# A change to a kernel

A Trainium2 kernel in Tile. Each change is traced through the code before it is run; then its result is given, and at the end why.

## The inputs

From the reference program:

~~~python
D_MODEL = 1024
BATCH = 1
SEQ = 512
DEPTH = 1
DEC_BATCH = 8
DEC_SEQ = 4
PAST_LEN = 2048
PAGE_SIZE = 128
MIX_WIDTH = D_MODEL
HEAD_DIM = 64
N_ATT_HEADS = (MIX_WIDTH // 2) // HEAD_DIM
ATT_WIDTH = N_ATT_HEADS * HEAD_DIM
N_ML_HEADS = 4
ML_WIDTH = MIX_WIDTH - ATT_WIDTH
ML_DK = ML_WIDTH // N_ML_HEADS
ML_DV = ML_DK
DILATED_PATTERNS = ((128, 1), (512, 4), (2048, 16))
MAX_WINDOW = 2048
ROPE_THETA = 10000.0
D_FF = 256 * ((8 * D_MODEL // 3 + 255) // 256)
ML_CHUNK = 128
NORM_EPS = 1e-6
IN_WIDTH = 3 * ATT_WIDTH + 4 * ML_WIDTH + 2 * N_ML_HEADS
kernel_name = "hymba_dilated_swa_mlstm_macaron_step"
_drawn_inputs = setup_inputs
def setup_inputs(seed: int = 0) -> dict:
    key = jax.random.key(seed)
    ks = jax.random.split(key, 24)
    f32 = jnp.float32
    def nrm(k, shape, scale):
        return jax.random.normal(k, shape, f32) * scale
    def gain(k, shape):
        return 1.0 + 0.02 * jax.random.normal(k, shape, f32)
    win_buf = min(MAX_WINDOW, PAST_LEN)
    return {
        'x_prompt': nrm(ks[0], (BATCH, SEQ, D_MODEL), 1.0),
        'x_sample': nrm(ks[1], (DEC_BATCH, DEC_SEQ, D_MODEL), 1.0),
        'cache_k_win': nrm(ks[2], (DEPTH, DEC_BATCH, win_buf, N_ATT_HEADS, HEAD_DIM), 1.0),
        'cache_v_win': nrm(ks[3], (DEPTH, DEC_BATCH, win_buf, N_ATT_HEADS, HEAD_DIM), 1.0),
        'state_C': nrm(ks[4], (DEPTH, DEC_BATCH, N_ML_HEADS, ML_DK, ML_DV), 0.3),
        'state_n': nrm(ks[5], (DEPTH, DEC_BATCH, N_ML_HEADS, ML_DK), 0.3),
        'state_m': jax.random.uniform(ks[6], (DEPTH, DEC_BATCH, N_ML_HEADS), f32, 0.0, 4.0),
        'ffn1_norm': gain(ks[7], (DEPTH, D_MODEL)),
        'ffn1_w_gate': nrm(ks[8], (DEPTH, D_MODEL, D_FF), D_MODEL ** -0.5),
        'ffn1_w_up': nrm(ks[9], (DEPTH, D_MODEL, D_FF), D_MODEL ** -0.5),
        'ffn1_w_down': nrm(ks[10], (DEPTH, D_FF, D_MODEL), D_FF ** -0.5),
        'mix_norm': gain(ks[11], (DEPTH, D_MODEL)),
        'w_in': nrm(ks[12], (DEPTH, D_MODEL, IN_WIDTH), D_MODEL ** -0.5),
        'q_norm': gain(ks[13], (DEPTH, HEAD_DIM)),
        'k_norm': gain(ks[14], (DEPTH, HEAD_DIM)),
        'b_igate': nrm(ks[15], (DEPTH, N_ML_HEADS), 0.1),
        'b_fgate': jnp.linspace(3.0, 6.0, N_ML_HEADS, dtype=f32)[None, :] + nrm(ks[16], (DEPTH, N_ML_HEADS), 0.1),
        'ml_out_norm': gain(ks[17], (DEPTH, N_ML_HEADS, ML_DV)),
        'w_out': nrm(ks[18], (DEPTH, MIX_WIDTH, D_MODEL), MIX_WIDTH ** -0.5),
        'ffn2_norm': gain(ks[19], (DEPTH, D_MODEL)),
        'ffn2_w_gate': nrm(ks[20], (DEPTH, D_MODEL, D_FF), D_MODEL ** -0.5),
        'ffn2_w_up': nrm(ks[21], (DEPTH, D_MODEL, D_FF), D_MODEL ** -0.5),
        'ffn2_w_down': nrm(ks[22], (DEPTH, D_FF, D_MODEL), D_FF ** -0.5),
    }
def setup_inputs(seed=0):
    import zlib
    import numpy as np
    out = dict(_drawn_inputs(seed))
    spreads = {}
    factors = {'ffn1_norm': 3.079,
     'q_norm': 26.935,
     'k_norm': 8.515,
     'b_igate': 8.0,
     'ml_out_norm': 25.181,
     'ffn2_norm': 7.66}
    for name, (base, spread) in spreads.items():
        noise = np.random.default_rng([zlib.crc32(name.encode()), seed]).standard_normal(out[name].shape)
        drawn = base * np.exp(spread * noise) if base else spread * noise
        out[name] = __import__('jax').numpy.asarray(drawn.astype(out[name].dtype))
    for name, factor in factors.items():
        out[name] = (out[name] * factor).astype(out[name].dtype)
    return out
~~~

## The kernel

This version passes the check below. Parts that the changes do not touch are left out, as marked.

~~~python
from collections import deque
from contextlib import ExitStack
import concourse.bass as bass
import concourse.tile as tile
from concourse import mybir
from concourse._compat import with_exitstack
F32 = mybir.dt.float32
F32R = mybir.dt.float32r
AF = mybir.ActivationFunctionType
OP = mybir.AluOpType
AX = mybir.AxisListType
PSUM = bass.MemoryType.PSUM
DRAM = bass.MemoryType.DRAM
P = 128
D = 1024
S = 512
B = 8
T = 4
NS = B * T
N = S + NS
HN = N // 2
KD = D // P
# ... lines 23 to 26 left out
PAST = 2048
# ... lines 28 to 33 left out
CH = S // P
FAR = 6
NK = P + T
G = B * NH
V1 = P + 1
HB = B // 2
KS = float(P) ** -0.5
NT2 = 61
SCORE_AHEAD = 1.5
SCORE_PRIO = 1
# ... lines 44 to 51 stand in the diff
        self.threads = []
        self.free = {"mm": [0.0] * 2, "aux": [0.0] * 4}
        self.port = deque(maxlen=8)
    def spawn(self, gen, prio=5, at=0.0, aux=0, cond=None):
        self.threads.append([prio, len(self.threads), at, aux, cond, gen])
        self.threads.sort(key=lambda h: h[0])
    def avail(self, kind, n):
        return n <= len(self.free[kind])
    def take(self, kind, n):
        self.free[kind].sort()
        for _ in range(n):
            self.t = max(self.t, self.free[kind].pop(0))
    def done(self, *tiles, kind="aux"):
        for p in tiles:
            self.free[kind].append(self.used[p.tensor.name][0] + 0.2)
    def runnable(self, h):
        if h[2] > self.t or (h[4] is not None and not h[4]()):
# ... lines 69 to 79 left out
    def poll(self):
        again = True
        while again:
            again = False
            for h in list(self.threads):
                if h in self.threads and self.runnable(h):
                    self.resume(h)
                    again = True
                    break
# ... lines 89 to 95 stand in the diff
            self.poll()
            if not cond():
                self.idle()
    def finish(self):
        self.poll()
        while self.threads:
            self.idle()
    def tensor_engine(self, at, cost):
        while self.busy and self.busy[0][1] < at - 3.4:
            self.busy.popleft()
        load = sum(b - max(a, at - 3.4) for a, b in self.busy)
        if load < 1.0:
            self.warm = False
        elif load > 3.0:
            self.warm = True
        end = at + cost * (1 if self.warm else 2)
        if self.busy and at - self.busy[-1][1] < 0.02:
            self.busy[-1][1] = end
        else:
            self.busy.append([at, end])
        return end, end
    def R(self, *aps):
        return max(self.ready.get(a.tensor.name, (0.0, ""))[0] for a in aps) + 0.2
    def U(self, *aps):
        return max(self.used.get(a.tensor.name, (0.0, ""))[0] for a in aps) + 0.2
    def after(self, seen, aps, eng):
        t = 0.0
        for a in aps:
            end, by = seen.get(a.tensor.name, (0.0, eng))
            if by == eng == "dma" and seen is self.used:
# ... lines 126 to 128 left out
    def issue(self, eng, cost, outs, ins, port=False):
        at = max(self.after(self.ready, ins, eng), self.after(self.used, outs, eng))
        if eng == "pe":
            self.t, end = self.tensor_engine(max(self.t, at), cost)
        elif eng == "dma":
            self.clock["hw"] = max(self.clock["hw"], at, self.t) + (0.65 if size(outs[0]) < 1024 else 0.47)
            end = self.clock[eng] = max(self.clock[eng], self.clock["hw"] + 0.65) + cost
            end += 0.77
        else:
            at = max(self.clock[eng], at, self.t)
            if port and eng == "dve":
                for a, b in self.port:
                    at = b if a <= at < b else at
            end = self.clock[eng] = at + cost
            if port and eng == "pool":
                self.port.append((at, end))
        for a in outs:
            self.ready[a.tensor.name] = (end, eng)
        for a in list(ins) + list(outs):
            if end >= self.used.get(a.tensor.name, (0.0, ""))[0]:
                self.used[a.tensor.name] = (end, eng)
def size(ap):
    n = 1
    for x in ap.shape[1:]:
        n *= x
    return n
class Engine:
    def __init__(self, order, name, raw):
        self.order, self.name, self.raw = order, name, raw
    def cost(self, op, out, ins, kw):
        n = max([size(out)] + [size(a) for a in ins])
# ... lines 160 to 166 stand in the diff
            if func in TABLES and TABLES[func] != self.order.table:
                self.order.table = TABLES[func]
                extra = 1.3
            extra += 0.19 if "accum_out" in kw else 0.0
            return extra + (0.18 if op == "copy" else 0.26) + n * 0.75e-3
        if self.name == "pool":
            return 0.1 + n * (2.3e-3 if op == "tensor_tensor" else 1.0e-3 if op == "memset" else 3.4e-3)
        if op == "reciprocal":
# ... lines 175 to 180 left out
    def __getattr__(self, op):
        fn = getattr(self.raw, op)
        def call(*args, **kw):
            if op == "activation":
                func = args[2]
                if TABLES.get(func) == 1 and self.order.table != 1:
                    self.raw.preload_act_table_set("natural_log_exp_and_others")
# ... lines 188 to 191 left out
            outs = [kw[k] for k in ("out", "accum_out") if k in kw]
            if "out" not in kw:
                outs.append(aps.pop(0))
            ins = aps + [v for k, v in kw.items() if isinstance(v, bass.AP) and k not in ("out", "accum_out")]
            c = self.cost(op, kw.get("out", args[0] if args else None), ins, kw)
            if op == "dma_start" and self.name == "pool":
                self.order.issue("pool", 1.0, [], ins)
                self.order.issue("dma", 0.1, outs, ins)
            else:
                port = op != "memset" and (len(ins) > 1 or op in ("tensor_scalar", "tensor_copy")) and all(
                    a.space == bass.MemoryType.SB for a in ins)
                self.order.issue(self.name, c, outs, ins, port)
# ... lines 204 to 206 left out
def hybrid_layer_kernel(ctx: ExitStack, tc: tile.TileContext, I: dict, C: dict, O: list):
    nc = tc.nc
    (y_prompt, y_sample, k_win_p, v_win_p, k_new_s, v_new_s, C_p, n_p, m_p, C_s, n_s, m_s) = O
    I = {k: (v[0] if v.shape[0] == 1 else v) for k, v in I.items()}
    gp = ctx.enter_context(tc.tile_pool(name="glob", bufs=1))
    wp = ctx.enter_context(tc.tile_pool(name="weights", bufs=1))
    pmm = ctx.enter_context(tc.tile_pool(name="pmm", bufs=2, space=PSUM))
    pax = ctx.enter_context(tc.tile_pool(name="pax", bufs=4, space=PSUM))
    dram = ctx.enter_context(tc.tile_pool(name="scratch", bufs=1, space=DRAM))
    ctx.enter_context(tc.manual_schedule())
    od = Order()
    act, dve, pool = Engine(od, "act", nc.scalar), Engine(od, "dve", nc.vector), Engine(od, "pool", nc.gpsimd)
    dma = Engine(od, "dma", nc.sync)
    dma2 = pool
    R, U, done = od.R, od.U, od.done
    def halves(ap):
        return ap.rearrange("p (a b) -> p a b", a=2)
    def aux():
        return pax.tile([P, 512], F32, name="aux", tag="aux")
    def bc(ap, axis, n):
        a = ap.unsqueeze(axis)
        shape = list(a.shape)
        shape[axis] = n
        return a.broadcast_to(shape)
    def t2(name, shape=(P, N), dt=F32):
        return gp.tile(list(shape), dt, name=name, tag="t2", bufs=NT2)
    def small(name, shape, bufs=1):
        return gp.tile(list(shape), F32, name=name, tag=name, bufs=bufs)
    def mm(out, lhsT, rhs, start=True, stop=True, beside=False, **kw):
        nc.tensor.matmul(out, lhsT, rhs, start=start, stop=stop, **kw)
        n = size(rhs)
        od.issue("pe", 0.05 if beside else n / (2180.0 if rhs.dtype == F32R else 595.0), [out], [lhsT, rhs])
    def tr(out, in_, idn):
        nc.tensor.transpose(out, in_, idn)
        od.issue("pe", 0.107, [out], [in_])
    def copy(out, in_):
# ... lines 243 to 255 stand in the diff
    dve.memset(epsc, EPS)
    xT = [None] * KD
    class Norm:
        def __init__(self, g0):
            self.g0 = g0
            self.x = [None] * KD
            self.begun = self.n = 0
            self.rows = False
            self.rb = None
        def add(self, m):
            x = xT[m]
            yield R(x) - 0.3
            g = gcol[:, self.g0 + m:self.g0 + m + 1]
            xh, xl = t2("xh", dt=F32R), t2("xl", dt=F32R)
            first = self.begun == 0
            self.begun += 1
            act.activation(xh, x, AF.Copy, scale=g)
            if self.rows:
                yield R(xh) - 0.3
                dve.scalar_tensor_tensor(xl, x, g, xh.bitcast(F32), op0=OP.mult, op1=OP.subtract)
                self.x[m] = (xh, xl)
                return
            sq = t2("sq")
            act.activation(sq, x, AF.Square)
            yield R(xh) - 0.3
            dve.scalar_tensor_tensor(xl, x, g, xh.bitcast(F32), op0=OP.mult, op1=OP.subtract)
            self.x[m] = (xh, xl)
            if first:
                self.acc = sq
            else:
                yield R(sq) - 0.3
                dve.tensor_tensor(self.acc, self.acc, sq, op=OP.add)
            self.n += 1
            if self.n == KD:
                od.spawn(self.finish(), 1, R(self.acc) - 0.2, 2)
        def finish(self):
            ms = aux(), aux()
            y, t = t2("rb"), t2("nt")
            for h in range(2):
                h_ = slice(h * HN, (h + 1) * HN)
                mm(ms[h][:, :HN], onesd, self.acc[:, h_])
                act.activation(t[:, h_], ms[h][:, :HN], AF.Ln, bias=epsc)
                act.activation(y[:, h_], t[:, h_], AF.Exp, scale=-0.5)
                act.activation(t[:, h_], y[:, h_], AF.Square)
            for h in range(2):
                h_ = slice(h * HN, (h + 1) * HN)
                dve.scalar_tensor_tensor(t[:, h_], ms[h][:, :HN], EPS, t[:, h_], op0=OP.add, op1=OP.mult)
                dve.tensor_scalar(t[:, h_], t[:, h_], -0.5, 1.5, op0=OP.mult, op1=OP.add)
                dve.tensor_tensor(y[:, h_], y[:, h_], t[:, h_], op=OP.mult)
            done(*ms)
            self.rb = y
            yield 0.0
        def xs(self, k):
            return self.x[k]
    class FastNorm(Norm):
# ... lines 311 to 336 stand in the diff
            for b in range(CH):
                dve.tensor_scalar(dg[:, b * P:(b + 1) * P], ident, y[:, b:b + 1], float(D), op0=OP.mult, op1=OP.mult)
            dve.tensor_scalar(ds, ident[0:NS, 0:NS], y[0:NS, CH:CH + 1], float(D), op0=OP.mult, op1=OP.mult)
            yield R(dg, ds) - 0.2, 2
            pa, pb_ = aux(), aux()
            for b in range(CH):
                mm(pa[:, b * P:(b + 1) * P], onesd, dg[:, b * P:(b + 1) * P])
            mm(pb_[:, 0:NS], onesd[0:NS], ds)
            r = t2("rb")
            copy(r[:, 0:S], pa)
            copy(r[:, S:N], pb_[:, 0:NS])
            done(pa, pb_)
            self.rb = r
            od.spawn(self.operands(), 2, R(r) - 0.2, 0, lambda: self.x[KD - 1] is not None)
        def finish(self):
            yield from super().finish()
            od.spawn(self.operands(), 2, R(self.rb) - 0.2)
        def half(self, h, j):
            o = t2("xn", (P, 2, HN))
            h_ = slice(h * HN, (h + 1) * HN)
            for i in range(2):
                m = 2 * j + i
                dve.scalar_tensor_tensor(o[:, i], xT[m][:, h_], gcol[:, self.g0 + m:self.g0 + m + 1], self.rb[:, h_],
                                         op0=OP.mult, op1=OP.mult)
            return o
        def split(self, name, j, t):
            hi, lo = t2("oh", (P, 2, HN), F32R), t2("ol", (P, 2, HN), F32R)
            yield R(t) - 0.3
            act.copy(hi, t)
            yield R(hi) - 0.3
            dve.tensor_tensor(lo, t, hi.bitcast(F32), op=OP.subtract)
            self.ops[(name, j)] = (hi, lo)
        def operands(self):
            left = [self.half(0, j) for j in range(2)]
            for j in range(2):
                yield from self.split("b11", j, left[j])
            right = [self.half(1, j) for j in range(2)]
            ts = []
            for j in range(2):
                t = t2("xd", (P, 2, HN))
                dve.tensor_tensor(t, right[j], left[j], op=OP.subtract)
                yield from self.split("t1", j, t)
                ts.append(t)
            low = []
            for j in range(2):
                low.append(self.half(1, 2 + j))
                dve.tensor_tensor(ts[j], low[j], ts[j], op=OP.subtract)
# ... lines 384 to 386 left out
            for j in range(2):
                dve.tensor_tensor(right[j], low[j], right[j], op=OP.subtract)
                yield from self.split("t3", j, right[j])
            left = []
            for j in range(2):
                left.append(self.half(0, 2 + j))
                yield from self.split("b21", j, left[j])
            for j in range(2):
                dve.tensor_tensor(ts[j], left[j], ts[j], op=OP.subtract)
                yield from self.split("t4", j, ts[j])
        def op(self, name, k):
            o = self.ops.get((name, k // 2))
            return o and (o[0][:, k % 2], o[1][:, k % 2])
    x_d = dram.tile([KD, P, N], F32, name="x_d")
    def spill():
        yield 0, 0, lambda: n2.n == KD
        for m in range(KD):
            yield R(xT[m]) - 0.3
            dma.dma_start(x_d[m], xT[m])
            xT[m] = None
            yield od.t + 1.0
    def reload():
        yield 0, 0, lambda: at[0] >= first_out - 1
        for m in range(KD):
            x = t2("x")
            dma.dma_start(x, x_d[m])
            xT[m] = x
            yield od.t + 1.0
    def rsqrt(y, v, t):
        act.activation(t, v, AF.Ln)
        act.activation(y, t, AF.Exp, scale=-0.5)
        act.activation(t, y, AF.Square)
        yield R(t) - 0.3
        dve.tensor_tensor(t, t, v, op=OP.mult)
        dve.tensor_scalar(t, t, -0.5, 1.5, op0=OP.mult, op1=OP.add)
        dve.tensor_tensor(y, y, t, op=OP.mult)
    class Raw:
        def __init__(self, w, r0, nk, cols, *more):
            self.w, self.cols = w, cols
            self.parts = [(r0, nk)] + list(more)
# ... lines 427 to 439 stand in the diff
                    dma.dma_start(self.t[:, k0:k0 + nk, :n * P], rows[:, c0:c0 + n * P].rearrange("(k p) c -> p k c", p=P))
                else:
                    for i, c in enumerate(self.cols):
# ... lines 443 to 467 stand in the diff
            self.left, self.t = 1, None
        def load(self):
            self.t = wp.tile([P, 8, 256], F32, name="wraw", tag="wraw", bufs=3)
            for i, w in enumerate(self.ws):
                rows = w[self.r0:self.r0 + 4 * P, self.c0:self.c0 + 2 * P]
                dma.dma_start(self.t[:, 4 * i:4 * i + 4], rows.rearrange("(k p) c -> p k c", p=P))
    class Fast:
        steps = (("b11", "a"), ("t1", "c"), ("t2", "a"), ("b22", "c"), ("t3", "a"), ("b21", "b"), ("t4", "a"))
# ... lines 476 to 478 left out
        def split(self, n):
            def wtile(name, dt):
                return wp.tile([P, 8, P], dt, name=name, tag="wsp", bufs=8)
# ... lines 482 to 486 left out
            if n == 0:
                src = a11
            elif n == 1:
                src = self.s = wtile("ws", F32)
                dve.tensor_tensor(src, a21, a22, op=OP.add)
            elif n == 2:
                src = self.s
                dve.tensor_tensor(src, src, a11, op=OP.subtract)
            elif n == 3:
                src = self.s
                dve.tensor_tensor(src, a12, src, op=OP.subtract)
            elif n == 4:
                src = a21
                dve.tensor_tensor(src, a11, src, op=OP.subtract)
            else:
                src = a12 if n == 5 else a22
            yield R(src) - 0.3
            hi, lo = wtile("whi", F32R), wtile("wlo", F32R)
            act.copy(hi, src)
            yield R(hi) - 0.3
            dve.tensor_tensor(lo, src, hi.bitcast(F32), op=OP.subtract)
            if n == 4:
                self.top.left = 0
            if n == 6:
                self.low.left = 0
            self.w[n] = (hi, lo)
    at, unit, used = [0], [0], [0]
    def run(jobs):
        raws = []
        pos, n = [], 0
        for j in jobs:
            for r in (j.top, j.low) if isinstance(j, Fast) else (j.raw,):
                if r and r not in raws:
                    raws.append(r)
            pos.append(n)
            n += 7 if isinstance(j, Fast) else 2
        def loader():
            for n, r in enumerate(raws):
                if n >= 3:
                    old = raws[n - 3]
                    yield 0, 0, lambda: old.left == 0
                    yield U(old.t)
                if r.t is None:
                    r.load()
            yield 0
        def splitter():
            for n, j in enumerate(jobs):
                if isinstance(j, Fast):
                    for s in range(7):
                        raw = j.low if s else j.top
                        yield 0, 0, lambda: unit[0] >= pos[n] + s - (3 if s == 1 else 2) and raw.t is not None
                        yield from j.split(s)
                else:
                    ahead = 3 if n and isinstance(jobs[n - 1], Fast) else 4
                    yield 0, 0, lambda: unit[0] >= pos[n] - ahead and (j.raw is None or j.raw.t is not None)
                    if j.raw:
                        yield R(j.raw.t) - 0.3
                    yield from j.split()
        od.spawn(loader(), 0)
        od.spawn(splitter(), 1)
        od.poll()
        def slot():
            od.need(lambda: od.avail("mm", 1))
            od.take("mm", 1)
            ps = pmm.tile([P, 2, 512], F32, name="mm", tag="mm")
# ... lines 552 to 560 stand in the diff
                    for h in hs:
                        mm(ps[:, h, :HN], w[:, k, :], x[:, h * HN:(h + 1) * HN],
                           start=j.start and k == 0 and a == 0, stop=j.stop and k == j.nk - 1 and a == 2)
                od.poll()
        def finish(j, ps):
            if j.stop:
                od.spawn(j.after(ps[:, :, :HN], ps), 0)
                od.poll()
        kept = [None]
        def fast(j, more):
            bank = {"a": kept[0] or slot()}
            for n, (name, b) in enumerate(j.steps):
                unit[0] += n > 0
                od.need(lambda: j.w[n] is not None)
                hi, lo = j.w[n]
                if n == 1:
                    od.need(lambda: sum(f <= od.t for f in od.free["aux"]) >= 2)
# ... lines 578 to 581 left out
                for i in range(2):
                    ps = bank[b][i] if b == "c" else bank[b][:, i]
                    for k in range(4):
                        od.need(lambda: j.op(name, k) is not None)
                        xh, xl = j.op(name, k)
                        for a, (w, x) in enumerate(((hi, xh), (hi, xl), (lo, xh))):
                            mm(ps[:, :HN], w[:, 4 * i + k, :], x, start=n in (0, 1, 5) and k == 0 and a == 0,
                               stop=k == 3 and a == 2, skip_group_check=True)
                        od.poll()
                od.spawn(j.post(n, bank, more), 0)
# ... lines 592 to 606 stand in the diff
                fast(j, isinstance(jobs[i + 3], Fast))
                continue
            if j.start:
                ps = slot()
            if j is jobs[-1]:
                for h in range(2):
                    products(j, ps, range(j.nk), (h,))
                    od.spawn(last_half(h, ps[:, h, :HN]), 0)
                    od.poll()
                continue
            products(j, ps, range(j.nk))
            finish(j, ps)
    def ffn_jobs(pre, get_norm, after):
        wg, wu, wd = I[pre + "_w_gate"], I[pre + "_w_up"], I[pre + "_w_down"]
        jobs = []
        for f0, f1 in zip(PARTS, PARTS[1:]):
# ... lines 623 to 625 left out
            def gate(f, zg=zg):
                def post(ps, full):
                    z = t2("zg")
                    yield 0, 0, lambda: get_norm().rb is not None
                    dve.tensor_tensor(halves(z), ps, halves(get_norm().rb), op=OP.mult)
                    done(full, kind="mm")
                    yield R(z) - 0.5
                    act.activation(z, z, AF.Silu)
                    zg[f] = z
                return post
            def hidden(f, z, hs=hs):
                yield R(z) - 0.3
                hh, hl = t2("hh", dt=F32R), t2("hl", dt=F32R)
                act.copy(hh, z)
                yield R(hh) - 0.3
                dve.tensor_tensor(hl, z, hh.bitcast(F32), op=OP.subtract)
                hs[f] = (hh, hl)
            def up(f, zg=zg, hidden=hidden):
                def post(ps, full):
                    z = t2("zu")
                    yield 0, 0, lambda: zg[f] is not None
                    dve.tensor_tensor(halves(z), ps, halves(get_norm().rb), op=OP.mult)
                    done(full, kind="mm")
# ... lines 649 to 652 left out
            def both(f, hidden=hidden):
                q, h, left = {}, [None, None], [2, 2]
# ... lines 655 to 667 left out
                def post(n, bank, more):
# ... lines 669 to 672 left out
                    elif n == 1:
                        t = keep("p5")
                        for i in range(2):
                            yield R(c[i]) - 0.3
                            act.copy(t[:, i], c[i][:, :HN])
                    elif n == 2:
                        yield R(a) - 0.3
                        act.copy(keep("p6"), a[:, :, :HN])
# ... lines 681 to 694 left out
                    elif n == 5:
# ... lines 696 to 699 left out
                        if not more:
                            done(b, kind="mm")
                        yield R(z) - 0.3
                        yield from gated(0, 0, z)
                    else:
# ... lines 705 to 707 left out
                        done(a, kind="mm")
                return post
            xs = lambda k: get_norm().x[k]
            op = lambda name, k: get_norm().op(name, k)
            for f in range(0, nf, 2):
                c0 = (f0 + f) * P
                if f0 + f >= PLAIN:
                    jobs.append(Fast(Halves((wg, wu), 0, c0), Halves((wg, wu), 4 * P, c0), op, both(f)))
                    continue
                cols = [c0, c0 + P]
                ru = Raw(wu, 0, 8, cols)
                if jobs or f0 or f:
# ... lines 720 to 726 stand in the diff
                    dve.scalar_tensor_tensor(halves(xT[m]), ps, 0.5, halves(xT[m]), op0=OP.mult, op1=OP.add)
                    done(full, kind="mm")
                    if last:
                        yield from after(m)
                    yield 0
                return post
            for m in range(0, KD, 2):
                r = Raw(wd, f0 * P, nf, [m * P, (m + 1) * P])
                for c in range(2):
                    jobs.append(Job(r, c, lambda k, hs=hs: hs[k], down(m + c)))
        return jobs
    n1, n2, n3 = FastNorm(0), Norm(8), FastNorm(16)
# ... lines 739 to 758 stand in the diff
        pg_ = aux()
# ... lines 760 to 783 stand in the diff
    def const(name, shape):
        t = small("c_" + name, shape)
        loads.append((t, C[name]))
        return t
    loads = []
    graw = small("graw", (P, KD, 8))
    loads.append((graw, w_in[:, 3584:3592].rearrange("(k p) c -> p k c", p=P)))
    grow = small("grow", (32, P))
    pool.memset(grow, 0.0)
    for i, n in enumerate(("mix_norm", "ffn2_norm")):
        loads.append((grow[8 * i + 8:8 * i + 16], I[n].rearrange("(m p) -> m p", p=P)))
    loads.append((grow[24:28], I["ml_out_norm"]))
    for i, n in enumerate(("q_norm", "k_norm")):
        g = I[n]
        r_ = [grow[28 + 2 * i + a:29 + 2 * i + a].rearrange("o (e d) -> o e d", e=2) for a in range(2)]
        loads.append((r_[0], sub(g, 0, [[0, 1], [0, 2], [1, HD]])))
        loads.append((r_[1][:, :, 0:32], sub(g, 32, [[0, 1], [0, 2], [1, 32]])))
        loads.append((r_[1][:, :, 32:64], sub(g, 0, [[0, 1], [0, 2], [1, 32]])))
# ... lines 802 to 807 left out
    bi, bf, m0 = small("bi", (NM, 1)), small("bf", (NM, 1)), small("m0", (NM, B))
    loads.append((bi, I["b_igate"].rearrange("(h o) -> h o", o=1)))
    loads.append((bf, I["b_fgate"].rearrange("(h o) -> h o", o=1)))
    loads.append((m0, I["state_m"].rearrange("b h -> h b")))
    ones_r = small("ones_r", (NM, P))
    nrow = small("nrow", (B * NM, P))
    loads.append((nrow, I["state_n"].rearrange("b h d -> (b h) d")))
    n0, nS, nP = small("n0", (P, B, NM)), small("nS", (P, B, NM)), small("nP", (P, NM))
    cols = small("cols", (P, CH + 1, 3, 32))
    big = {}
    def masks_in():
        yield 0, 0, lambda: at[0] >= last_fast + 2
        a = wp.tile([P, 8, P], F32, name="ca", tag="wsp", bufs=8).rearrange("p k c -> p (k c)")
        b = wp.tile([P, 4 * P + NK + 2 * FAR * 32], F32, name="cb", tag="wsp", bufs=8)
        n = 0
        for t, names in ((a, (("maskA", S), ("bmask", 2 * NS), ("caus", P), ("ones", NS))), (b, (("maskR", 4 * P + NK),))):
            n = 0
            for name, w in names:
                big[name] = t[:, n:n + w]
                dma.dma_start(big[name], C[name])
# ... lines 828 to 858 left out
    def rope(dst, g, i, last):
        zs, sqs = [None] * 2, [None] * 2
        def scales():
            yield 0, 0, lambda: rb() is not None
            if not rb2:
                rb2.append(t2("rb2", (64, N)))
                act.activation(rb2[0], rb()[0:64], AF.Square)
            yield R(rb2[0], *sqs) - 0.2, 2
            v, y, t = t2("rv", (64, N)), t2("ry", (64, N)), t2("rw", (64, N))
            mss = aux(), aux()
            for h, ms in enumerate(mss):
                h_ = slice(h * HN, (h + 1) * HN)
                for e in range(2):
                    mm(ms[32 * e:32 * e + 32, :HN], big["ones"], sqs[e][:, h_], beside=e > 0, tile_position=(0, 32 * e))
                dve.tensor_tensor(v[:, h_], ms[0:64, :HN], rb2[0][:, h_], op=OP.mult)
            done(*mss)
            yield R(v) - 0.3
            act.activation(t, v, AF.Ln, bias=epsc[0:64])
            act.activation(y, t, AF.Exp, scale=-0.5)
            act.activation(t, y, AF.Square)
            yield R(y) - 0.3
            dve.tensor_tensor(y, y, rb()[0:64], op=OP.mult)
            yield R(t) - 0.3
            dve.scalar_tensor_tensor(t, v, EPS, t, op0=OP.add, op1=OP.mult)
            dve.tensor_scalar(t, t, -0.5, 1.5, op0=OP.mult, op1=OP.add)
            dve.tensor_tensor(y, y, t, op=OP.mult)
            yield R(y)
            n = 2 * i + g
            for e in range(2):
                dma.dma_start(y_d[n, 2 * e:2 * e + 2], y[32 * e:32 * e + 2])
            ys = t2("rs"), t2("rs")
            for e in range(2):
                for d in range(2):
                    dma.dma_start(ys[e][64 * d:64 * d + 64], sub(y_d, (4 * n + 2 * e + d) * N, [[0, 64], [1, N]]))
            for e in range(2):
                yield R(zs[e], ys[e]) - 0.3
                q = t2("rq")
                dve.tensor_tensor(q, zs[e], ys[e], op=OP.mult)
                dst[2 * g + e] = q
            od.spawn(last(g), 2, R(*dst[2 * g:2 * g + 2]))
        def half(e):
            def post(ps, full):
                yield 0, 0, lambda: i in tabs
                raw, r, z, sq = t2("rz"), t2("rr"), t2("rz2"), t2("rs")
# ... lines 903 to 986 left out
    def far_scores():
        order = [(b, i) for b in range(B) for i in range(FAR)]
        ks, qs = {}, {}
# ... lines 990 to 1025 left out
    def near_scores():
# ... lines 1027 to 1036 left out
        for g in range(2):
            kts = []
            ks = [load_cache(kc, 4 * g + b4, FAR) for b4 in range(2)]
# ... lines 1040 to 1093 left out
        done(full, kind="mm")
# ... lines 1095 to 1099 left out
        act.activation(y, y, AF.Exp, scale=-1.0)
# ... lines 1101 to 1167 left out
    def attn_pair(j, po, qbs):
        for qb in qbs:
            nk = qb + 1
# ... lines 1171 to 1184 left out
            for e in range(2):
                act.activation(s2[e][:, 0:w], s2[e][:, 0:w], AF.Exp, bias=mx[:, e:e + 1], scale=0.125,
                               accum_out=dn[:, e:e + 1])
# ... lines 1188 to 1225 left out
    def sample_soft(g, out):
# ... lines 1227 to 1237 left out
        sa = t2("scA", (P, S))
# ... lines 1239 to 1245 left out
        dve.tensor_reduce(nm, mx, axis=AX.X, op=OP.max)
# ... lines 1247 to 1249 left out
        act.activation(sa, sa, AF.Exp, bias=nm, scale=0.125, accum_out=dn[:, 0:1])
# ... lines 1251 to 1269 left out
    def sample_att():
# ... lines 1271 to 1277 left out
        for g in range(2):
# ... lines 1279 to 1284 left out
            pa_, pb_, dn = o[0]
# ... lines 1286 to 1394 left out
    def ml_head(h):
# ... lines 1396 to 1429 left out
        ss = small("ss", (P, CH + 1), 2)
# ... lines 1431 to 1494 left out
        for i, c0 in enumerate(C0):
# ... lines 1496 to 1501 left out
            for b in range(HB):
                at_ = S + T * (HB * i + b) + T - 1
# ... lines 1504 to 1560 left out
    jobs.append(Job(None, 0, mxs, gates, split=gate_split))
# ... lines 1562 to 1583 left out
    def store(m):
        yield R(xT[m]), 2
        pa, pb_ = aux(), aux()
# ... lines 1587 to 1627 left out
def constants():
# ... lines 1629 to 1633 left out
    pos = np.concatenate([np.arange(S), PAST + np.tile(np.arange(T), B)]).astype(f)
# ... lines 1635 to 1676 left out
def kernel(**inputs):
# ... lines 1678 to 1684 left out
    for name in _INS:
        a = _np.ascontiguousarray(inputs[name])
        arrays[f"in_{name}_dram"] = a
        ins[name] = nc.dram_tensor(f"in_{name}_dram", a.shape, _mybir.dt.from_np(a.dtype), kind="ExternalInput").ap()
# ... lines 1689 to 1691 left out
    for i, (shape, dtype) in enumerate(_OUTS):
        dt = _mybir.dt.from_np(_np.dtype(dtype))
        outs.append(nc.dram_tensor(f"out_{i}_dram", shape, dt, kind="ExternalOutput").ap())
# ... lines 1695 to 1698 left out
~~~

## The check

Each version is built for the chip and then run in the instruction-level simulator with its race detector on. The run must end, and the outputs must be finite and agree with the reference within bounds. A version can fail by a data race, a semaphore race, a deadlock, NaN or inf, wrong values, a read of memory that it has not written, or a refusal by the build. The simulator fills memory that was never written with NaN and refuses most reads of bytes that still belong to an earlier tile. Tile gives a tile its slot at its first write; tiles of one tag take their slots in the order in which the code first writes them, while other ready work may be reordered; a deadlock over slots is found when the kernel is built.

## Change 1, to the kernel above

~~~diff
--- before.py
+++ after.py
@@ -44,8 +44,9 @@
 TABLES = {AF.Silu: 0, AF.Exp: 1, AF.Ln: 1}
 class Order:
     def __init__(self):
-        self.t = 0.0
-        self.clock = {"act": 0.0, "dve": 0.0, "pool": 0.0, "dma": 0.0, "hw": 0.0}
+        self.t = 0.8
+        self.clock = {"act": 3.1, "dve": 0.8, "pool": 0.8, "dma": 0.0, "hw": 0.0}
+        self.filler = None
         self.busy, self.warm = deque(), False
         self.ready, self.used = {}, {}
         self.table = None
@@ -89,7 +90,9 @@
     def idle(self):
         later = [h[2] for h in self.threads if h[2] > self.t] + [f for f in self.free["aux"] if f > self.t]
         assert later, "nothing left to wait for"
-        self.t = min(later)
+        while self.filler and self.t < min(later) - 0.15:
+            self.filler()
+        self.t = max(self.t, min(later))
         self.poll()
     def need(self, cond):
         while not cond():
@@ -160,7 +163,7 @@
         sbuf = all(a.space == bass.MemoryType.SB for a in [out] + ins)
         if self.name == "dma":
             b = 4 * size(out) * out.shape[0]
-            return max(0.1, b / (3.6e5 if self.order.t > 15.0 else 2.7e5))
+            return max(0.1, b / (3.6e5 if self.order.t > 15.0 else 3.2e5))
         if self.name == "act":
             func = kw.get("func")
             extra = 0.0
@@ -243,13 +246,17 @@
         (act.copy if od.clock["act"] <= od.clock["dve"] + 0.1 else dve.tensor_copy)(out, in_)
     def sub(ap, offset, dims):
         return bass.AP(tensor=ap.tensor, offset=ap.offset + offset, ap=dims)
+    xsm = I["x_sample"].flatten_outer_dims()
     ident = small("ident", (P, P))
-    dma.dma_start(ident, C["ident"])
+    gcol = small("gcol", (P, 32))
+    grow1 = small("grow1", (KD, P))
+    xst = [t2("xst", (NS, 512)) for _ in range(2)]
+    for n, (t, a) in enumerate([(ident, C["ident"]), (grow1, I["ffn1_norm"].rearrange("(m p) -> m p", p=P))]
+                               + [(xst[c], xsm[:, c * 512:(c + 1) * 512]) for c in range(2)]):
+        nc.scalar.dma_start(t, a)
+        od.ready[t.tensor.name] = (2.4 + 0.5 * n, "dma")
     nc.scalar.preload_act_table_set("natural_log_exp_and_others")
     od.table = 1
-    gcol = small("gcol", (P, 32))
-    grow1 = small("grow1", (KD, P))
-    dma.dma_start(grow1, I["ffn1_norm"].rearrange("(m p) -> m p", p=P))
     onesd = small("onesd", (P, P))
     dve.memset(onesd, 1.0 / D)
     epsc = small("epsc", (P, 1))
@@ -311,26 +318,28 @@
         def __init__(self, g0):
             super().__init__(g0)
             self.ops = {}
-        def from_rows(self, blocks):
+        def from_rows(self, blocks, last):
             self.rows = True
-            ssa, ssd = small("ssa", (P, 2, 2)), small("ssd", (P, 3, 2))
+            sums = {e: small("ss" + e, (P, CH + 1, 4)) for e in ("act", "dve")}
+            for t in sums.values():
+                pool.memset(t, 0.0)
+            work = [(R(x) - 0.2, x[:, b], P, b, c) for c, x in enumerate(blocks) for b in range(CH)]
+            work += [(R(x) - 0.2, x, NS, CH, c) for c, x in enumerate(last)]
+            for at_, x, n, b, c in work:
+                yield at_, 0, lambda: min(od.clock[e] for e in sums) < od.t + 0.15
+                e = min(sums, key=od.clock.get)
+                o = sums[e][0:n, b, c:c + 1]
+                j = t2("sj", (P, size(x)))[0:n]
+                if e == "act":
+                    act.activation(j, x, AF.Square, accum_out=o)
+                else:
+                    dve.tensor_tensor_reduce(out=j, in0=x, in1=x, scale=1.0, scalar=0.0, op0=OP.mult, op1=OP.add,
+                                             accum_out=o)
+            od.spawn(self.scales(*sums.values()), 0, R(*sums.values()) - 0.2)
+        def scales(self, sa, sd):
             v, y, t = (small(n, (P, CH + 1)) for n in ("rsv", "rsy", "rst"))
-            pool.memset(ssd, 1.0)
-            for c in range(2):
-                xb, xs_ = blocks[c]
-                for b, x in enumerate(xb + [xs_]):
-                    yield R(x) - 0.2
-                    n = NS if b == CH else P
-                    j = t2("sj", (P, 512))
-                    if b < 2:
-                        act.activation(j[0:n], x, AF.Square, accum_out=ssa[:, b, c:c + 1])
-                    else:
-                        dve.tensor_tensor_reduce(out=j[0:n], in0=x, in1=x, scale=1.0, scalar=0.0, op0=OP.mult,
-                                                 op1=OP.add, accum_out=ssd[0:n, b - 2, c:c + 1])
-            od.spawn(self.scales(ssa, ssd, v, y, t), 0, R(ssa, ssd) - 0.2)
-        def scales(self, ssa, ssd, v, y, t):
-            dve.tensor_tensor(v[:, 0:2], ssa[:, :, 0], ssa[:, :, 1], op=OP.add)
-            dve.tensor_tensor(v[:, 2:5], ssd[:, :, 0], ssd[:, :, 1], op=OP.add)
+            dve.tensor_tensor(sa, sa, sd, op=OP.add)
+            dve.tensor_reduce(out=v, in_=sa, axis=AX.X, op=OP.add)
             dve.tensor_scalar(v, v, 1.0 / D, EPS, op0=OP.mult, op1=OP.add)
             yield from rsqrt(y, v, t)
             dg, ds = t2("dg", (P, S)), t2("ds", (NS, NS))
@@ -427,13 +436,14 @@
             self.nk = sum(n for _, n in self.parts)
             self.left = len(cols)
             self.t = None
+            self.pieces = [(0, self.nk)]
         def load(self):
             self.t = wp.tile([P, 8, 256], F32, name="wraw", tag="wraw", bufs=3)
             self.load_cols()
         def load_cols(self):
             c0, n = self.cols[0], len(self.cols)
             together = all(c == c0 + i * P for i, c in enumerate(self.cols))
-            k0 = 0
+            k0, self.at = 0, []
             for r0, nk in self.parts:
                 rows = self.w[r0:r0 + nk * P]
                 if together:
@@ -443,25 +453,30 @@
                         dma.dma_start(self.t[:, k0:k0 + nk, i * P:(i + 1) * P],
                                       rows[:, c:c + P].rearrange("(k p) c -> p k c", p=P))
                 k0 += nk
+                self.at.append(R(self.t) - 0.2)
+            if len(self.at) > len(self.pieces):
+                self.at = self.at[-1:]
     class Job:
         def __init__(self, raw, c, xs, after, start=True, stop=True, split=None):
             self.raw, self.c, self.xs, self.after = raw, c, xs, after
             self.start, self.stop, self.custom = start, stop, split
             self.nk = raw.nk if raw else KD
-            self.w = None
+            self.w, self.wk = None, 0
         def split(self):
             hi = wp.tile([P, 8, P], F32R, name="whi", tag="wsp", bufs=8)
             lo = wp.tile([P, 8, P], F32R, name="wlo", tag="wsp", bufs=8)
-            nk = self.nk
             if self.custom:
                 self.custom(hi, lo)
-            else:
-                src = self.raw.t[:, :nk, self.c * P:(self.c + 1) * P]
-                act.copy(hi[:, :nk], src)
+                self.w, self.wk = (hi, lo), self.nk
+                return
+            for t, (a, b) in zip(self.raw.at, self.raw.pieces):
+                src = self.raw.t[:, a:b, self.c * P:(self.c + 1) * P]
+                yield t - 0.1
+                act.copy(hi[:, a:b], src)
                 yield R(hi) - 0.3
-                dve.tensor_tensor(lo[:, :nk], src, hi[:, :nk].bitcast(F32), op=OP.subtract)
-                self.raw.left -= 1
-            self.w = (hi, lo)
+                dve.tensor_tensor(lo[:, a:b], src, hi[:, a:b].bitcast(F32), op=OP.subtract)
+                self.w, self.wk = (hi, lo), b
+            self.raw.left -= 1
     class Halves:
         def __init__(self, ws, r0, c0):
             self.ws, self.r0, self.c0 = ws, r0, c0
@@ -552,9 +567,9 @@
             od.poll()
             return ps
         def products(j, ps, ks, hs=(0, 1)):
-            od.need(lambda: j.w is not None)
-            hi, lo = j.w
             for k in ks:
+                od.need(lambda: j.wk > k)
+                hi, lo = j.w
                 od.need(lambda: j.xs(k) is not None)
                 xh, xl = j.xs(k)
                 for a, (w, x) in enumerate(((hi, xh), (hi, xl), (lo, xh))):
@@ -592,15 +607,19 @@
                 od.poll()
             kept[0] = bank["b"] if more else None
         first = [(j, slot()) for j in jobs[:2]]
-        for ks in (range(0, 4), range(4, 8)):
-            for i, (j, ps) in enumerate(first):
-                for k in ks:
-                    products(j, ps, (k,))
-                    used[0] = max(used[0], k + 1)
-                    od.poll()
-                if 7 in ks:
-                    finish(j, ps)
-                    at[0], unit[0] = i + 1, pos[i + 1]
+        def filler():
+            mm(first[1][1][:, 1, 3 * P:4 * P - 64], onesd, onesd[:, 0:64], skip_group_check=True)
+        od.filler = filler
+        for i, ks in ((0, (0, 1)), (0, (2, 3)), (1, (0, 1, 2, 3)), (0, (4, 5)), (1, (4, 5)), (0, (6, 7)), (1, (6, 7))):
+            j, ps = first[i]
+            for k in ks:
+                products(j, ps, (k,))
+                used[0] = max(used[0], k + 1)
+                od.poll()
+            if 7 in ks:
+                finish(j, ps)
+                at[0], unit[0] = i + 1, pos[i + 1]
+        od.filler = None
         for i, j in enumerate(jobs[2:]):
             at[0], unit[0] = i + 2, pos[i + 2]
             if isinstance(j, Fast):
@@ -720,7 +739,9 @@
                     rg = [Raw(wg, 0, 8, cols)] * 2
                     jobs += [Job(rg[i], i, xs, gate(f + i)) for i in range(2)]
                 else:
-                    jobs += [Job(Raw(wg, 0, 8, [cols[i]]), 0, xs, gate(f + i)) for i in range(2)]
+                    rg = Raw(wg, 0, 4, cols[:1], (4 * P, 4)), Raw(wg, 0, 8, cols[1:])
+                    rg[0].pieces = [(0, 4), (4, 8)]
+                    jobs += [Job(rg[i], 0, xs, gate(f + i)) for i in range(2)]
                 jobs += [Job(ru, i, xs, up(f + i)) for i in range(2)]
             def down(m, last=f1 == NF):
                 def post(ps, full):
@@ -739,20 +760,13 @@
     jobs = ffn_jobs("ffn1", lambda: n1, n2.add)
     last_fast = max(n for n, j in enumerate(jobs) if isinstance(j, Fast))
     xp4 = I["x_prompt"].rearrange("(b p) d -> p b d", p=P)
-    xsm = I["x_sample"].flatten_outer_dims()
     xin = []
-    for c in range(2):
-        xs_ = t2("xst", (NS, 512))
-        blocks = []
-        for b in range(CH):
-            xb = t2("xt", (P, 512))
-            dma.dma_start(xb, xp4[:, b, c * 512:(c + 1) * 512])
-            blocks.append(xb)
-        dma.dma_start(xs_, xsm[:, c * 512:(c + 1) * 512])
-        xin.append((blocks, xs_))
-        if c == 0:
-            jobs[0].raw.load()
-            jobs[1].raw.load()
+    for c in range(4):
+        xb = wp.tile([P, CH, 256], F32, name="xt", tag="wsp", bufs=8)
+        dma.dma_start(xb, xp4[:, :, c * 256:(c + 1) * 256])
+        xin.append(xb)
+        if c < 2:
+            jobs[c].raw.load()
     jobs[2].raw.load()
     def start():
         yield R(grow1), 1
@@ -760,24 +774,23 @@
         tr(pg_[:, 0:KD], grow1, ident[0:KD, 0:KD])
         dve.tensor_copy(gcol[:, 0:KD], pg_[:, 0:KD])
         done(pg_)
-        for c in range(2):
-            blocks, xs_ = xin[c]
-            for m in range(4):
-                x = t2("x")
-                yield R(xs_, *blocks), 2, lambda: 4 * c + m < used[0] + 4
-                pa, pb_ = aux(), aux()
-                for b in range(CH):
-                    tr(pa[:, b * P:(b + 1) * P], blocks[b][:, m * P:(m + 1) * P], ident)
-                tr(pb_[:, 0:NS], xs_[:, m * P:(m + 1) * P], ident[0:NS, 0:NS])
-                yield R(pb_) - 0.3
-                copy(x[:, 0:S], pa)
-                copy(x[:, S:N], pb_[:, 0:NS])
-                xT[4 * c + m] = x
-                done(pa, pb_)
-                od.spawn(n1.add(4 * c + m), 0)
+        for m in range(KD):
+            blocks, xs_ = xin[m // 2], xst[m // 4]
+            x = t2("x")
+            yield R(xs_, blocks), 2, lambda: m < used[0] + 4
+            pa, pb_ = aux(), aux()
+            for b in range(CH):
+                tr(pa[:, b * P:(b + 1) * P], blocks[:, b, m % 2 * P:(m % 2 + 1) * P], ident)
+            tr(pb_[:, 0:NS], xs_[:, m % 4 * P:(m % 4 + 1) * P], ident[0:NS, 0:NS])
+            yield R(pb_) - 0.3
+            copy(x[:, 0:S], pa)
+            copy(x[:, S:N], pb_[:, 0:NS])
+            xT[m] = x
+            done(pa, pb_)
+            od.spawn(n1.add(m), 0)
         yield 0
     od.spawn(start(), 1)
-    od.spawn(n1.from_rows(xin), 2)
+    od.spawn(n1.from_rows(xin, xst), 2)
     rb = lambda: n2.rb
     w_in, w_out = I["w_in"], I["w_out"]
     mxs = n2.xs
~~~

### Trace

1. What each hunk alters.
 - `Order.__init__`: start clocks, new `filler`. `idle`: may call it. DMA cost constant.
 - Head loads: `ident`, `grow1` and two `xst` (tag t2) go by `nc.scalar.dma_start`.
 - `from_rows`/`scales`: tiles `ssact`, `ssdve` [128,5,4] replace `ssa`, `ssd`; `sj` takes `size(x)` columns.
 - `Raw`/`Job.split`: `pieces`, `at`, `wk`; split by pieces.
 - `products` waits on `j.wk > k`.
 - First-two-jobs loop: new order, plus `filler`, a matmul into bank 1 of the second mm slot, columns 384 to 447.
 - First gate: `Raw(wg, 0, 4, cols[:1], (4 * P, 4))`.
 - `xin`: four [128,4,256] tiles in tag wsp (bufs 8). `start`: one loop over m.

2. Clocks. `t`, `clock` and `ready` steer the order in which code is emitted, and in places the engine (`copy`, `from_rows`) and the number of fillers. Data ordering on the chip comes from Tile's dependencies, so an optimistic `od.ready[...] = 2.4 + 0.5 * n` cannot let a read pass its DMA. The scalar queue may issue DMAs, and the four loads fill tiles whose readers come later in code.

3. Row sums. Who writes each byte of `sums`? `pool.memset(t, 0.0)` covers both whole tiles. Blocks write b = 0..3, c = 0..3; samples write rows 0..31, b = 4, c = 0..1. Each (b, c) goes to exactly one of the two tiles. `sa + sd` is [128,5,4]; the reduce over X gives [128,5], the shape of `v`. Rows 32..127 of column 4 become 0, then EPS, so Ln is finite. The prompt's 1024 columns are 4 x 256 and the sample's 2 x 512. Values match the old sums.

4. Operands of the squares. `x[:, b]` is [128,256] and `j` is [128,256]; a sample is [32,512] and `j` is a [128,512] tile cut to 32 rows. Both tensor inputs are SBUF and start at partition 0, so there is no quadrant mismatch.

5. Raw pieces. `rg[0]`: parts (0,4) and (512,4), so nk = 8, `k0` runs 0 then 4, and `at` has two entries for pieces (0,4),(4,8). Other raws keep one piece; more parts leave `self.at[-1:]`, the latest, so `zip` yields one pass over all nk. The splitter's `yield R(j.raw.t) - 0.3` precedes it. After piece one `wk` is 4, so k = 0..3 may run; k = 4 needs `wk` 8. The custom path sets `wk` to `self.nk`, 8 for a job without raw. No matmul is emitted ahead of the writes to its k range.

6. Slots of wsp. Each `xt` holds 4*256*4 = 4096 bytes, equal to [128,8,128] fp32. Four xt plus hi/lo of jobs 0 and 1 make eight. Job 2's pair must displace xt tiles. Could `act.copy(hi)` be emitted before the last square or transpose of xt0, which would deadlock the act queue? The splitter waits for raw2, last in the DMA order: with 512 KiB at 1.64 µs, the modelled ends are about xt0 4.3, raw0 6.0, xt1 7.6, raw1 9.3, xt2 10.9, xt3 12.5, raw2 15.8. Transposes of m = 0..3 need no `used`, and the squares of xt0 and xt1 wake at about 4.3 and 7.6. Roughly 8 µs remain for eight squares of about half a microsecond over two engines. Job 3 waits for `unit` 2, after job 0's last matmul, when job 0's own hi/lo are being released too. No cycle shows.

7. Transposes. `xin[m // 2]`, columns `m % 2 * P`: m = 0 takes xt0 0..127, m = 3 takes xt1 128..255, m = 7 takes xt3 128..255. Samples use `xst[m // 4]`, `m % 4 * P`: m = 7 gives 384..511. The gate `m < used[0] + 4` lets m = 4 start after k = 0 and m = 7 after k = 3, before job 0 needs k = 4. No wait cycle.

8. Loop order. Job 0 runs (0,1),(2,3),(4,5),(6,7); job 1 runs 0..3, (4,5), (6,7). Each has k ascending, start at 0, stop at 7, and `finish` once. The two jobs use separate bank pairs.

9. The filler. Shape: out [128,64], lhsT `onesd` [128,128], rhs [128,64], all fp32, written first by `dve.memset(onesd, 1.0 / D)`. Products touch columns 0..271, so no data overlaps. But `start` defaults to True: by the Trainium skill's PSUM page, a `first_mm` matmul clears the written bits of the whole 2 KiB bank on its quadrants. If a filler ran between job 1's k = 3 and k = 4, the h = 1 half would overwrite its partial sum, giving wrong finite values. `skip_group_check=True` would silence the group check.

10. Does it run there? Fillers are emitted only from `idle`, from a failed `need`. In job 1's k = 0..3 the operands were already used by job 0 and `wk` becomes 8 in one piece, so once k = 0 passes nothing is lacking. The remaining points are `xs(4)` to `xs(7)` in job 0. Modelled: job 0 begins near 7.3 and each k costs six matmuls of 0.125, 0.75 µs; k = 2,3 wait for xt1's chain and end near 12. Job 1's four take 3 µs, plus interleaved transposes, to about 15.5 or later. xt2 is in by about 11, its transposes run by about 12.3, copy and `xh` take some 1.3 µs, so `xs(4)` is set near 13.5 and `xs(5)` near 14. xt3 lands at 12.5; m = 6, 7 are split by about 16, while `xs(6)` is asked for after another 3 µs. A colder array only delays the PE and adds slack.

11. So the estimate puts all fillers before job 1's k = 0, whose `start` clears the bits anyway. After the loop `od.filler = None` precedes any further `need`, and `finish` only polls, so no filler lands on a bank being read. Some cost lines are left out, so this rests on about 1.5 µs of modelled slack.

12. Weighing. Row sums, pieces, indices and slots close. The riskiest new access is the filler's `mm(first[1][1][:, 1, 3 * P:4 * P - 64], ...)`; `od.need(lambda: j.xs(k) is not None)` being already true at k = 4..7 keeps it out of the open group. The forecast is a pass; wrong values from a cleared bank is the main alternative, with a slot deadlock behind it.

Verdict before the run: it passes the check (chance of passing: 69 in 100).

### Result

The version deadlocked.

~~~text
DeadlockException: Deadlock detected!
Tile wlo_298 (needed by I-325, InstTensorTensor from kernel.py::191) is waiting for a slot of tag 'wsp' of pool 'weights' (bufs=8); all of that tag's slots are held by whi_171, whi_229, whi_297, wlo_172, wlo_230, xt_91, xt_95, xt_97.
Tile wraw_438 (needed by I-439, InstDMACopy from kernel.py::191) is waiting for a slot of tag 'wraw' (without tag= or offset=, a tile's tag is its name) of pool 'weights' (bufs=3); all of that tag's slots are held by wraw_238, wraw_281, wraw_99.
If the tiles on a line above must be live at the same time, raise bufs= for their tag or give some of them another tag.
  line 1708, in kernel: with _tile.TileContext(nc) as tc:
~~~

## Trying a fix

`wlo_298` is the third `whi`/`wlo` pair, so job 2's. The pairs 171/172 and 229/230 and `whi_297` hold five slots of `wsp`. `xt_91`, `xt_95` and `xt_97` hold three. Only the first `xt` was freed, so an access of `xt_91` comes after I-325. That is likely a row square: the clause `min(od.clock[e] for e in sums) < od.t + 0.15` starves `from_rows`, whose priority is 2, while copies and splits run both clocks ahead. Step 6 counted only the squares' own time. Moving `xt` into tag `wsp` set this off. `wraw_438` follows, as `wraw_99` waits for job 2's split. A repair must emit every access of the first two `xt` tiles before that split. The printed filler can also clear job 1's open bank (step 9), so it is mended too.

~~~diff
--- before.py
+++ after.py
@@ -319,4 +319,5 @@
             super().__init__(g0)
             self.ops = {}
+            self.squared = 0
         def from_rows(self, blocks, last):
             self.rows = True
@@ -327,5 +328,6 @@
             work += [(R(x) - 0.2, x, NS, CH, c) for c, x in enumerate(last)]
             for at_, x, n, b, c in work:
-                yield at_, 0, lambda: min(od.clock[e] for e in sums) < od.t + 0.15
+                yield at_, 0, lambda: self.squared < 2 * CH or min(od.clock[e] for e in sums) < od.t + 0.15
+                self.squared += 1
                 e = min(sums, key=od.clock.get)
                 o = sums[e][0:n, b, c:c + 1]
@@ -555,4 +557,6 @@
                     ahead = 3 if n and isinstance(jobs[n - 1], Fast) else 4
                     yield 0, 0, lambda: unit[0] >= pos[n] - ahead and (j.raw is None or j.raw.t is not None)
+                    if n == 2:
+                        yield 0, 0, lambda: n1.squared >= 2 * CH and xT[3] is not None
                     if j.raw:
                         yield R(j.raw.t) - 0.3
@@ -609,5 +613,6 @@
         first = [(j, slot()) for j in jobs[:2]]
         def filler():
-            mm(first[1][1][:, 1, 3 * P:4 * P - 64], onesd, onesd[:, 0:64], skip_group_check=True)
+            mm(first[1][1][:, 1, 3 * P:4 * P - 64], onesd, onesd[:, 0:64], start=not begun, skip_group_check=True)
+        begun = []
         od.filler = filler
         for i, ks in ((0, (0, 1)), (0, (2, 3)), (1, (0, 1, 2, 3)), (0, (4, 5)), (1, (4, 5)), (0, (6, 7)), (1, (6, 7))):
@@ -615,4 +620,6 @@
             for k in ks:
                 products(j, ps, (k,))
+                if i == 1:
+                    begun.append(k)
                 used[0] = max(used[0], k + 1)
                 od.poll()
~~~

Job 2's pair now waits until the eight squares and four transposes of the first two `xt` tiles are emitted. Pairs 0, 1 and 2 plus two `xt` tiles make eight slots; later pairs replace finished ones. The eight squares no longer wait on the clocks, so the gate cannot starve. After job 1 begins, fillers leave the written bits alone. The remaining risks are the shifted emission order, which may expose another slot cycle or the assertion in `idle`, and a wrong guess about `xt_91`'s late reader. Chance of passing: 74 in 100.

The patched version passed the check.

The run confirms that this order builds and that the outputs agree; the patched version was not run on a chip. The late square was a guess that also rests on left-out lines of `runnable`: the message shows that `xt_91` was still held, not which read came late, and the gate covers squares and transposes alike. No run tested the filler hunk alone. The patch cures the slot fault and gives up clock pacing for eight squares. "four transposes" should be four groups, sixteen block transposes. "so the gate cannot starve" is too strong: the gate also awaits `xT[3]`. "A repair must emit" is too strict: another tag or more slots, where memory allows, would also break the cycle, as the message says. "fillers leave the written bits alone" is not exact: a filler with `start=False` clears none, but it still sets the bits of its own columns, which job 1 does not use.

## Why change 1 failed

The rule comes from the stated check: a slot goes at the first write, in code order within a tag. So, as this kernel's `tc.manual_schedule()` keeps each engine's instructions in the order emitted, each read of a tile whose slot is to be reused must be emitted ahead of that write, or at least not behind work that needs it. Before the change the rows lay in `t2`, with `NT2 = 61` slots, and did not compete with the weight splits for the eight of `wsp`.

On a chip. The build stops while the instructions are being ordered, so no program exists and nothing reaches a chip.

The trace in hindsight. Step 6 went wrong. It counted the eight slots correctly and asked the right question, but closed it with "Roughly 8 µs remain for eight squares" and "No cycle shows". It assumed that squares are emitted when their data arrives.

The same engines carry priority 0 and 1 work. By the printed ACT rates, four `xh` activations of 544 columns cost about 0.67 µs each, and the hi copies of jobs 0 and 1 about 2.1 µs together: some 4.7 µs, before squares or transpose copies. The step itself found job 2 gated only by its raw load, a modelled time rather than a dependency on the reads. That was enough to see that no line orders them.

Step 12 repeated the error in saying that the slots close, and ranked wrong values from the filler above the slot deadlock. The build stopped before any value was computed, and the patched version altered the filler, so its run does not settle step 10's slack estimate.

To carry over. When, under `tc.manual_schedule()`, tiles are moved into a tag whose slots later tiles must reuse, find the line that forces every read of the old tile to be emitted before the new tile's first write, or at least not behind work that waits for that write. A modelled-time margin in an emission-ordering scheduler with priorities and engine-idle conditions is not such a line.
